# A change to a kernel

A Trainium2 kernel in raw Bass. Each change is traced through the code before it is run; then its result is given, and at the end why.

## The inputs

From the reference program:

~~~python
D_MODEL = 1024
BATCH = 1
SEQ = 512
DEPTH = 1
HEAD_DIM = 64
A_HEADS = 4
IDX_HEADS = 8
IDX_DIM = 32
DSA_TOPK_MAX = 256
B_HEADS = 4
B_KV_HEADS = 2
WINDOW = 128
C_HEADS = 4
MOBA_BLOCK = 256
MOBA_TOPK = 3
MOBA_Q_CHUNK = 64
D_HEADS = 4
Q_BLOCK = 128
N_BRANCH = 4
BRANCH_WIDTH = 4 * HEAD_DIM
PEER_HEADS = 8
N_KEYS = 128
N_EXPERTS = N_KEYS * N_KEYS
PEER_QDIM = 128
PEER_TOPK = 16
PEER_CHUNK = 128
LN_EPS = 1e-5
NEG_INF = -1e30
DEEPNORM_ALPHA = (2 * DEPTH) ** 0.25
DEEPNORM_BETA = (8 * DEPTH) ** -0.25
IN_WIDTHS = (
    A_HEADS * HEAD_DIM, HEAD_DIM, HEAD_DIM,
    IDX_HEADS * IDX_DIM, IDX_DIM, IDX_HEADS,
    B_HEADS * HEAD_DIM, B_KV_HEADS * HEAD_DIM, B_KV_HEADS * HEAD_DIM,
    C_HEADS * HEAD_DIM, C_HEADS * HEAD_DIM, C_HEADS * HEAD_DIM,
    D_HEADS * HEAD_DIM, D_HEADS * HEAD_DIM, D_HEADS * HEAD_DIM,
    N_BRANCH * D_MODEL,
)
IN_COLS = sum(IN_WIDTHS)
V_COLUMN_GROUPS = (2, 8, 11, 14)
kernel_name = 'hybrid_dsa_swa_moba_stickbreak_peer'
def setup_inputs(seed: int = 0) -> dict:
    key = jax.random.key(seed)
    ks = jax.random.split(key, 13)
    nrm = lambda k, shape: jax.random.normal(k, shape, jnp.float32)
    x = nrm(ks[0], (BATCH, SEQ, D_MODEL))
    bounds = np.concatenate([[0], np.cumsum(IN_WIDTHS)])
    col_scale = np.ones((IN_COLS,), np.float32)
    for gi in V_COLUMN_GROUPS:
        col_scale[bounds[gi]:bounds[gi + 1]] = DEEPNORM_BETA
    w_in = nrm(ks[1], (DEPTH, D_MODEL, IN_COLS)) * (D_MODEL ** -0.5) * jnp.asarray(col_scale)
    w_branch = nrm(ks[2], (DEPTH, N_BRANCH, BRANCH_WIDTH, D_MODEL)) * (BRANCH_WIDTH ** -0.5 * DEEPNORM_BETA)
    w_out = nrm(ks[3], (DEPTH, D_MODEL, D_MODEL)) * (D_MODEL ** -0.5 * DEEPNORM_BETA)
    attn_sinks = 0.5 * nrm(ks[4], (DEPTH, B_HEADS))
    ln1_g = 1.0 + 0.02 * nrm(ks[5], (DEPTH, D_MODEL))
    ln1_b = 0.02 * nrm(ks[6], (DEPTH, D_MODEL))
    peer_wq = nrm(ks[7], (DEPTH, D_MODEL, PEER_HEADS * PEER_QDIM)) * (D_MODEL ** -0.5)
    peer_subkeys = nrm(ks[8], (DEPTH, PEER_HEADS, 2, N_KEYS, PEER_QDIM // 2)) * ((PEER_QDIM // 2) ** -0.5)
    peer_u = nrm(ks[9], (DEPTH, N_EXPERTS, D_MODEL)) * (D_MODEL ** -0.5 * DEEPNORM_BETA)
    peer_v = nrm(ks[10], (DEPTH, N_EXPERTS, D_MODEL)) * ((PEER_HEADS * PEER_TOPK) ** -0.5 * DEEPNORM_BETA)
    ln2_g = 1.0 + 0.02 * nrm(ks[11], (DEPTH, D_MODEL))
    ln2_b = 0.02 * nrm(ks[12], (DEPTH, D_MODEL))
    return {'x': x, 'w_in': w_in, 'w_branch': w_branch, 'w_out': w_out, 'attn_sinks': attn_sinks,
            'ln1_g': ln1_g, 'ln1_b': ln1_b, 'peer_wq': peer_wq, 'peer_subkeys': peer_subkeys,
            'peer_u': peer_u, 'peer_v': peer_v, 'ln2_g': ln2_g, 'ln2_b': ln2_b}
def setup_inputs(seed=0):
    import zlib
    import numpy as np
    out = dict(_drawn_inputs(seed))
    spreads = {}
    factors = {'attn_sinks': 8.0,
     'ln1_g': 2.697,
     'ln1_b': 2.731,
     'peer_wq': 4.89,
     'peer_subkeys': 4.872,
     'peer_u': 5.183,
     'peer_v': 4.875,
     'ln2_g': 2.827,
     'ln2_b': 2.887}
    for name, (base, spread) in spreads.items():
        noise = np.random.default_rng([zlib.crc32(name.encode()), seed]).standard_normal(out[name].shape)
        drawn = base * np.exp(spread * noise) if base else spread * noise
        out[name] = jnp.asarray(drawn.astype(out[name].dtype))
    for name, factor in factors.items():
        out[name] = (out[name] * factor).astype(out[name].dtype)
    return out
~~~

## The kernel

This version passes the check below. Parts that the changes do not touch are left out, as marked.

~~~python
import concourse.bass as bass
from concourse import mybir
F32 = mybir.dt.float32
F32R = mybir.dt.float32r
U32 = mybir.dt.uint32
ALU = mybir.AluOpType
ACT = mybir.ActivationFunctionType
P = 128
S = 512
NT = S // P
DM = 1024
KC = DM // P
HD = 64
SCALE = HD ** -0.5
NH = 4
IH, ID = 8, 32
IDX_SCALE = (IH * ID) ** -0.5
TOPK = 128
EH, EK = 8, 16
NK = 128
ALPHA = 2.0 ** 0.25
EPS = 1e-5
BIG = 1.0e30
UNSEEN = -2.0e38
TAKEN = -3.0e38
SLOPES = [2.0 ** (-8.0 * i / 12) for i in range(1, 13)]
N_IDX = 3
N_FIRST = N_IDX + 6
N_FILL = 29
N_ATT = N_FIRST + N_FILL
N_MERGE = 24
U_OUT = N_ATT + N_MERGE
U_WQ = U_OUT + KC
U_EXP = U_WQ + KC
U_VAL = U_EXP + P
U_END = U_VAL + P
RAW = 4
HI_AHEAD = 3
LO_AHEAD = 2
TOK = 32
BANK_EXP = N_ATT + 16
DT = S - P
NB = DT // TOK
N_QUAD = DT // 4
FIRST_UNITS, ROUTE_UNITS, MARK_UNITS = 16, 12, 16
TAIL = FIRST_UNITS + 3 * (ROUTE_UNITS + MARK_UNITS)
MARK_DOTS = 12
U_SLOTS, V_SLOTS = 4, 6
V_GELU = 19
def routed_at(j):
    return FIRST_UNITS + (j - 1) * (ROUTE_UNITS + MARK_UNITS)
def lo_plan():
    plan, pool, dve = {}, 0, 0
    for n in range(U_EXP + LO_AHEAD, U_END):
        k = n - LO_AHEAD - U_EXP
        if k < FIRST_UNITS or (k < TAIL and (k - FIRST_UNITS) % (ROUTE_UNITS + MARK_UNITS) < ROUTE_UNITS):
            pool += 1
            plan[n] = ("pool", pool)
        else:
            dve += 1
            plan[n] = ("dve", dve)
    return plan
HEADS = [("C", h) for h in range(NH)] + [("D", h) for h in range(NH)] + \
        [("B", h) for h in range(NH)] + [("A", h) for h in range(NH)]
Y_SLOT = {"A": 0, "B": 2, "C": 4, "D": 6}
SET = {"C": 0, "B": 0, "D": 6, "A": 6}
SLOPE = {"A": SLOPES[0::3], "B": SLOPES[1::3], "C": SLOPES[2::3]}
V_CHUNK = {"A": 0, "C": 1, "D": 3, "B": 5}
UNITS = [("proj", s) for s in (6, 7, 9)] + [("proj", s) for s in range(6)] + \
# ... lines 70 to 73 left out
V_UNITS = {2: (9, 0), 7: (4, 1), 8: (5, 2), 13: (10, 3), 14: (11, 4), 20: (4, 5)}
QK_DONE = {"C": 7, "D": 13, "B": 20, "A": 27}
MERGE = []
# ... lines 77 to 81 left out
Y_SPLIT = {(12, 1): (0, 1), (13, 0): (2,), (13, 1): (3,), (14, 0): (4,), (14, 1): (5,), (15, 0): (6,)}
def keys_of(kind, t):
    return (max(t - 1, 0) * P, (1 if t == 0 else 2) * P) if kind == "B" else (0, (t + 1) * P)
def row_at(kind, t):
    return 2 * P * t if kind == "B" else P * t * (t + 1) // 2
def col_at(kt):
    return S * kt - P * kt * (kt - 1) // 2
# ... lines 89 to 100 left out
        by = "dve" if what[0] == "u" and HEADS[what[1]][0] == "D" else "act"
# ... lines 102 to 105 left out
def peer_block(nc, xT, x_rows, w_units, u_units, v_rows, u_rows, sinks, ln1_g, ln1_b, subk, ln2_g, ln2_b,
# ... lines 107 to 110 left out
    def at(name, kb, shape, dt=F32):
        return nc.alloc_sbuf_tensor_at(name, shape, dt, offset=base + int(kb * 1024))
# ... lines 113 to 117 left out
    R = 80
# ... lines 119 to 135 left out
    iota = at("iota", R + 124, [P, P])
# ... lines 137 to 168 left out
    c_col = at("c_col", R + 11.5, [P, EH * EK], U32)
    pick = at("pick", R + 12, [P, 3, P])
    i_T = at("i_T", R + 13.5, [P, 2, P])
    g_hi = at("g_hi", R + 14.5, [P, P], F32R)
    g_lo = at("g_lo", R + 15, [P, P], F32R)
    g_sum = at("g_sum", R + 15.5, [P, 2, EH])
    left = at("left", R + 16, [P, 2, 4, P], F32R)
    right = at("right", R + 20, [P, 2, 4, 2, P], F32R)
    gelu_t = at("gelu_t", R + 32, [P, 2, DT])
    stage = [at(f"stage{i}", R + 84 + 16 * i, [P, P, TOK]) for i in range(2)]
    eid = at("eid", R + 121.5, [P, P], U32)
    g_own = at("g_own", R + 122, [P, P])
    h_own = at("h_own", R + 122.5, [P, P])
    w_own = at("w_own", R + 123, [P, P])
    u_got = [at(f"u_got{i}", R + kb, [P, DM]) for i, kb in enumerate((28, 116, 36, 40))]
    v_got = [at(f"v_got{i}", R + 84 + 4 * i, [P, DM]) for i in range(V_SLOTS)]
    own = [at(f"own{i}", R + 108 + 4 * i, [P, DM]) for i in range(2)]
    gate_in = [at(f"gate_in{i}", R + 0 + 6 * i, [P, NB, 4, TOK]) for i in range(2)]
    gelu_in = [at(f"gelu_in{i}", R + 16 + 6 * i, [P, 4, DT]) for i in range(2)]
    gh_hi = at("gh_hi", R + 44, [P, 4, DT], F32R)
    gh_lo = at("gh_lo", R + 50, [P, 4, DT], F32R)
    gh = at("gh", R + 56, [P, 2, DT])
    ln2_gt = at("ln2_gt", R + 60, [P, DM])
    ln2_bt = at("ln2_bt", R + 64, [P, DM])
    ps = nc.alloc_psum_tensor("ps", [P, 8, S], F32)
    def sem(name):
        return nc.alloc_semaphore(name)
# ... lines 196 to 199 left out
    hi_done, lo_done, unit_done, bank_read = (sem(n) for n in ("hi_done", "lo_done", "unit_done", "bank_read"))
# ... lines 201 to 218 left out
    gelu_out = [sem(f"gelu_out{i}") for i in range(2)]
    route_step, gexp_in, gexp_done, pick_set, pickT_full, pickT_set = (sem(n) for n in (
        "route_step", "gexp_in", "gexp_done", "pick_set", "pickT_full", "pickT_set"))
    mark_set, gate_full, gate_read = sem("mark_set"), sem("gate_full"), sem("gate_read")
    stage_out = [sem(f"stage_out{i}") for i in range(2)]
    eid_set, dot_done, own_gelu, fma_done = (sem(n) for n in ("eid_set", "dot_done", "own_gelu", "fma_done"))
    u_in = [sem(f"u_in{i}") for i in range(U_SLOTS)]
    v_in = [sem(f"v_in{i}") for i in range(V_SLOTS)]
    gate_back = [sem(f"gate_back{i}") for i in range(2)]
    gelu_back = [sem(f"gelu_back{i}") for i in range(2)]
    gh_set, gh_hi_set, gh_lo_set, var2_set, std2_set, out_set = (sem(n) for n in (
        "gh_set", "gh_hi_set", "gh_lo_set", "var2_set", "std2_set", "out_set"))
    def wait_lo(engine, n):
        if n < U_EXP + LO_AHEAD:
            engine.wait_ge(lo_done, n + 1)
        else:
            by, count = lo_by[n]
            engine.wait_ge(lo_pool if by == "pool" else lo_dve, count)
    def pair_slot(p):
        return Y_SLOT[HEADS[2 * p][0]] + p % 2
    def branch_bank(c, n):
        return ps[:, (2 + n if c >= NH else (7, 6, 4, 5)[n] if c % 2 else (2, 3, 0, 1)[n]), :]
    def score_bank(s):
        return ps[:, 2 + s % 2, :]
    def softmax_index(u):
        return u if u < 4 else u - 4
    def keys_scored(u, i):
        return 3 - i if HEADS[u][0] == "D" else i
    with nc.Block() as block:
        @block.sync
        def _(sp):
            def load_unit(n, src):
                if n >= RAW:
                    wait_lo(sp, n - RAW)
                sp.dma_start(raw[:, n % RAW, :], src).then_inc(raw_in[n % RAW], 16)
            load_unit(0, w_units[0])
            for i in range(4):
                sp.dma_start(x_raw[:, 2 * i:2 * i + 2, :], xT[:, 2 * i:2 * i + 2, :]).then_inc(x_in[i], 16)
            for n in range(1, RAW):
                load_unit(n, w_units[n])
            sp.dma_start(sink_t, sinks.to_broadcast([P, NH])).then_inc(const_in, 16)
            for n in range(RAW, U_OUT):
                load_unit(n, w_units[n])
                if n == U_OUT - 6:
                    sp.wait_ge(y_lo_set, 8)
                    sp.dma_start(x_tok[:], x_rows.rearrange("(t p) d -> p t d", p=P)).then_inc(xtok_in, 16)
            for n in range(U_OUT, U_OUT + 4):
                load_unit(n, w_units[n])
            sp.wait_ge(unit_done, U_OUT)
            sp.dma_start(ln_g[:], ln1_g.to_broadcast([P, DM])).then_inc(ln_in, 16)
            sp.dma_start(ln_b[:], ln1_b.to_broadcast([P, DM])).then_inc(ln_in, 16)
            sp.wait_ge(sk_zero, 1)
            for half in range(2):
                sp.dma_start(sk_raw[HD * half:HD * half + HD, :, NK * half:NK * half + NK],
                             subk[half]).then_inc(sk_in, 16)
            for n in range(U_OUT + 4, U_EXP):
                load_unit(n, w_units[n])
            def load_gates(m):
                slot = m % 2
                if m >= 2:
                    sp.wait_ge(gh_set, 4 * (m - 1))
                for s in range(2):
                    sp.wait_ge(gelu_out[s], 32 * m + 32)
                sp.dma_start(gate_in[slot][:], gate_d[:, :, 4 * m:4 * m + 4, :].rearrange("b p j t -> p b j t"))\
                    .then_inc(gate_back[slot], 16)
                sp.dma_start(gelu_in[slot][:], gelu_d[4 * m:4 * m + 4].rearrange("j p t -> p j t"))\
                    .then_inc(gelu_back[slot], 16)
            for j in range(P):
                load_unit(U_EXP + j, u_units[j])
                if j == P - 12:
                    sp.wait_ge(gate_read, N_QUAD)
                    for s in range(2):
                        sp.wait_ge(stage_out[s], 16 * (NB // 2))
                    load_gates(0)
                    load_gates(1)
                    sp.dma_start(ln2_gt[:], ln2_g.to_broadcast([P, DM])).then_inc(ln2_in, 16)
                    sp.dma_start(ln2_bt[:], ln2_b.to_broadcast([P, DM])).then_inc(ln2_in, 16)
            for m in range(P // RAW):
                if m >= 2:
                    load_gates(m)
                for k in range(RAW):
                    load_unit(U_VAL + 4 * m + k, v_rows[:, 4 * m + k, :])
            for t in range(NT):
                if t < NT - 1:
                    sp.wait_ge(out_set, t + 1)
                else:
                    sp.wait_ge(last_set, 1)
                sp.dma_start(out[t * P:(t + 1) * P, :], x_tok[:, t, :]).then_inc(out_done, 16)
            sp.wait_ge(out_done, 16 * NT)
        @block.gpsimd
        def _(pool):
            step = [0]
            def link(ins):
                step[0] += 1
                ins.then_inc(const_step, 1)
                pool.wait_ge(const_step, step[0])
            def select(t, op, fill, base, pattern, mult):
                link(pool.affine_select(out=t, in_=t, compare_op=op, fill=fill, base=base, pattern=pattern,
                                        channel_multiplier=mult))
            def split_lo(n, in_loop=0):
                pool.wait_ge(hi_done, in_loop + n + 1)
                pool.tensor_tensor(w_lo[:, n % RAW, :], raw[:, n % RAW, :], w_hi[:, n % RAW, :].bitcast(F32),
                                   ALU.subtract).then_inc(lo_done, 1)
            def times_g(t, g_tile, norm_sem, done):
                pool.wait_ge(norm_sem, t + 1)
                pool.tensor_tensor(x_tok[:, t, :], x_tok[:, t, :], g_tile[:], ALU.mult).then_inc(done, 1)
# ... lines 325 to 344 left out
            link(pool.memset(neg_ones[:], -1.0))
            pool.iota(iota[:], pattern=[[1, P]], base=0, channel_multiplier=0, **exact).then_inc(consts, 1)
            for n in range(4, U_EXP + LO_AHEAD):
                if n in (U_WQ, U_WQ + 1):
# ... lines 349 to 354 left out
                if n == U_OUT + 4:
                    pool.wait_ge(unit_done, U_OUT)
                    pool.memset(sk_raw[:], 0.0).then_inc(sk_zero, 1)
                split_lo(n)
            def expert_lo(k):
                n = U_EXP + k + LO_AHEAD
                pool.wait_ge(hi_done, n + 1)
                pool.tensor_tensor(w_lo[:, n % RAW, :], raw[:, n % RAW, :], w_hi[:, n % RAW, :].bitcast(F32),
                                   ALU.subtract).then_inc(lo_pool, 1)
            def get_u(e):
                if e >= U_SLOTS:
                    pool.wait_ge(dot_done, e - U_SLOTS + 1)
                pool.indirect_dma_start(
                    out=u_got[e % U_SLOTS][:], out_offset=None, in_=u_rows,
                    in_offset=bass.IndirectOffsetOnAxis(ap=eid[:, e:e + 1], axis=0)).then_inc(u_in[e % U_SLOTS], 16)
            def get_v(e):
                if e >= V_SLOTS:
                    pool.wait_ge(fma_done, e - V_SLOTS + 1)
                pool.indirect_dma_start(
                    out=v_got[e % V_SLOTS][:], out_offset=None, in_=v_rows.rearrange("p a d -> (p a) d"),
                    in_offset=bass.IndirectOffsetOnAxis(ap=eid[:, e:e + 1], axis=0)).then_inc(v_in[e % V_SLOTS], 16)
            for k in range(FIRST_UNITS):
                expert_lo(k)
            pool.wait_ge(eid_set, 1)
            for e in range(U_SLOTS):
                get_u(e)
            for b in range(1, NT):
                for k in range(ROUTE_UNITS):
                    expert_lo(routed_at(b) + k)
                for i in range(MARK_DOTS):
                    get_u(U_SLOTS + MARK_DOTS * (b - 1) + i)
            for e in range(U_SLOTS + 3 * MARK_DOTS, P):
                get_u(e)
            for s in range(2):
                pool.wait_ge(stage_out[s], 16 * (NB // 2))
            for e in range(P):
                get_v(e)
            pool.wait_ge(ln2_in, 32)
            for t in range(NT - 1):
                times_g(t, ln2_gt, norm2_set, scaled2_set)
                pool.wait_ge(scaled2_set, t + 1)
                pool.tensor_tensor(x_tok[:, t, :], x_tok[:, t, :], ln2_bt[:], ALU.add).then_inc(out_set, 1)
        @block.scalar
        def _(act):
            def split_hi(n):
                act.wait_ge(raw_in[n % RAW], 16 * (n // RAW + 1))
                if n >= RAW:
                    act.wait_ge(unit_done, n - RAW + 1)
                act.activation(w_hi[:, n % RAW, :], raw[:, n % RAW, :], ACT.Copy).then_inc(hi_done, 1)
            def projected(n):
                kind, k = UNITS[n]
                act.wait_ge(unit_done, n + 1)
                act.activation(projT[:, k, :] if kind == "proj" else gates[:, k, :], ps[:, n % 2, :], ACT.Copy)\
                    .then_inc(bank_read, 1)
            def v_to_tokens(n):
                i = plan["v", n][0]
                act.wait_ge(tp_full, i + 1)
                act.activation(v_tok[:, V_UNITS[n][1]], ps[:, 4 + i % 2, :].rearrange("p (t c) -> p t c", t=NT),
                               ACT.Copy).then_inc(tp_read_act, 1)
# ... lines 414 to 462 left out
            def unit(n):
                if n + HI_AHEAD < U_END:
                    split_hi(n + HI_AHEAD)
                projected(n)
# ... lines 467 to 523 left out
            def root(t, var_sem, std_sem):
                act.wait_ge(var_sem, t + 1)
                act.activation(stdev[:, t:t + 1], var_eps[:, t:t + 1], ACT.Sqrt).then_inc(std_sem, 1)
            def hT_high(t):
                act.wait_ge(hT_full, t + 1)
                act.activation(tok_hi[:, :, t * P:(t + 1) * P],
                               ps[:, 2 * t:2 * t + 2, :].rearrange("p a (c q) -> p (a c) q", c=4), ACT.Copy)\
                    .then_inc(hT_hi, 1)
# ... lines 532 to 543 left out
            for h in range(EH):
                n = U_WQ + h
                if h >= 1:
                    split_hi(n + HI_AHEAD)
                act.wait_ge(unit_done, n + 1)
                act.activation(q_hi[:, h, :], ps[:, h, :], ACT.Copy).then_inc(q_hi_set, 1)
            for f in range(16):
                act.wait_ge(sub_full, f + 1)
                act.activation(sub[:, f // 4, S * (f % 4):S * (f % 4) + S], ps[:, 2 + f % 4, :], ACT.Copy)\
                    .then_inc(sub_set, 1)
            def expert_unit(j):
                n = U_EXP + j
                split_hi(n + HI_AHEAD)
                act.wait_ge(unit_done, n + 1)
                if j >= 2:
                    act.wait_ge(gelu_out[j % 2], 16 * (j // 2))
                act.activation(gelu_t[:, j % 2, :], ps[:, j % 2, 0:DT], ACT.Gelu).then_inc(bank_read, 1)
                act.wait_ge(bank_read, BANK_EXP + j + 1)
                act.dma_start(gelu_d[j], gelu_t[:, j % 2, :]).then_inc(gelu_out[j % 2], 16)
            def take_gates(q):
                body, quad = q // 8, q % 8
                act.wait_ge(gate_full, q + 1)
                if quad == 0 and body >= 2:
                    act.wait_ge(stage_out[body % 2], 16 * (body // 2))
                act.activation(stage[body % 2][:, :, 4 * quad:4 * quad + 4],
                               ps[:, 2 + q % 4, :].rearrange("p (t j) -> p j t", t=4), ACT.Copy).then_inc(gate_read, 1)
            def store_gates(body):
                act.wait_ge(gate_read, 8 * body + 8)
                act.dma_start(gate_d[body].rearrange("p j t -> p (j t)"),
                              stage[body % 2][:].rearrange("p j t -> p (j t)")).then_inc(stage_out[body % 2], 16)
            def gate_exp(b):
                act.wait_ge(gexp_in, b + 1)
                act.activation(pick[:, 2, :], pick[:, 2, :], ACT.Exp).then_inc(gexp_done, 1)
# ... lines 577 to 580 left out
            for b in range(1, NT):
                for k in range(ROUTE_UNITS):
                    expert_unit(routed_at(b) + k)
                    if k == 0 and b > 1:
                        store_gates(4 * (b - 1) - 1)
                    if k == ROUTE_UNITS - 3:
                        gate_exp(b)
                for k in range(MARK_UNITS):
                    expert_unit(routed_at(b) + ROUTE_UNITS + k)
                    if k % 4 == 0 and k > 0:
                        store_gates(4 * (b - 1) + k // 4 - 1)
                    for quad in (2 * k, 2 * k + 1):
                        take_gates(32 * (b - 1) + quad)
            def gh_high(j):
                act.wait_ge(gh_set, j + 1)
                if j >= 4:
                    act.wait_ge(unit_done, U_VAL + j - 3)
                act.activation(gh_hi[:, j % 4, :], gh[:, j % 2, :], ACT.Copy).then_inc(gh_hi_set, 1)
            for j in range(TAIL, P - 1):
                expert_unit(j)
                if j == TAIL:
                    store_gates(NB - 1)
            gh_high(0)
            gh_high(1)
            expert_unit(P - 1)
            for j in range(P):
                if U_VAL + j + HI_AHEAD < U_END:
                    split_hi(U_VAL + j + HI_AHEAD)
                if j + 2 < P:
                    gh_high(j + 2)
                if j == V_GELU:
                    act.wait_ge(dot_done, P)
                    act.activation(h_own[:], h_own[:], ACT.Gelu).then_inc(own_gelu, 1)
            for t in range(NT):
                root(t, var2_set, std2_set)
        @block.vector
        def _(dve):
            step = [0]
            def link(ins):
                step[0] += 1
                ins.then_inc(dve_step, 1)
                dve.wait_ge(dve_step, step[0])
            for c in range(0, KC, 2):
                dve.wait_ge(x_hi, c // 2 + 1)
                dve.tensor_tensor(tok_lo[:, c:c + 2, :], x_raw[:, c:c + 2, :], tok_hi[:, c:c + 2, :].bitcast(F32),
                                  ALU.subtract).then_inc(x_lo, 1)
            dve.wait_ge(const_in, 16)
            link(dve.tensor_scalar(sink8, sink_t, 1.0 / SCALE, None, ALU.mult))
# ... lines 629 to 728 left out
            def store_y(p):
                dve.wait_ge(pv_done, 2 * p + 2)
                dve.tensor_copy(y[:, pair_slot(p), :], ps[:, 6 + p % 2, :]).then_inc(y_set, 1)
            def y_low(p, y_):
                dve.wait_ge(y_hi_set, p + 1)
                dve.tensor_tensor(y_lo[pair_slot(p)][:], y_, y_hi[pair_slot(p)][:].bitcast(F32), ALU.subtract)\
                    .then_inc(y_lo_set, 1)
# ... lines 736 to 796 left out
            def plus_b(t, b_tile, scaled, done):
                dve.wait_ge(scaled, t + 1)
                dve.tensor_tensor(x_tok[:, t, :], x_tok[:, t, :], b_tile[:], ALU.add).then_inc(done, 1)
            def last_tile(g_tile, b_tile, done):
                link(dve.tensor_tensor(x_tok[:, NT - 1, :], x_tok[:, NT - 1, :], g_tile[:], ALU.mult))
                dve.tensor_tensor(x_tok[:, NT - 1, :], x_tok[:, NT - 1, :], b_tile[:], ALU.add).then_inc(done, 1)
# ... lines 803 to 835 left out
            def settled(ins):
                n_step[0] += 1
                ins.then_inc(route_step, 1)
                dve.wait_ge(route_step, n_step[0])
            def expert_lo(k):
                n = U_EXP + k + LO_AHEAD
                dve.wait_ge(hi_done, n + 1)
                dve.tensor_tensor(w_lo[:, n % RAW, :], raw[:, n % RAW, :], w_hi[:, n % RAW, :].bitcast(F32),
                                  ALU.subtract).then_inc(lo_dve, 1)
# ... lines 845 to 858 left out
            def route(b):
# ... lines 860 to 874 left out
                for h, p in halves:
                    ins = dve.max_index(i_top[:, h, p, 8:16], s_top[:, h, p, 8:16], work[:, h, p, :])
                settled(ins)
                settled(dve.tensor_tensor(
                    cand[:], s_top[:, :, 0, :].unsqueeze(3).to_broadcast([P, EH, EK, EK]),
                    s_top[:, :, 1, :].unsqueeze(2).to_broadcast([P, EH, EK, EK]), ALU.add))
                rows = cand[:].rearrange("p h a c -> p h (a c)")
# ... lines 882 to 893 left out
                dve.tensor_tensor(pick[:, 2, :].rearrange("p (h k) -> p h k", h=EH), c_top[:],
                                  c_top[:, :, 0:1].to_broadcast([P, EH, EK]), ALU.subtract).then_inc(gexp_in, 1)
                for h in range(EH):
                    ins = dve.max_index(c_pos[:, h, 8:16], c_top[:, h, 8:16], rows[:, h, :])
# ... lines 898 to 917 left out
                dve.tensor_tensor(to[:].rearrange("p (h k) -> p h k", h=EH), g,
                                  g_sum[:, 1, :].unsqueeze(2).to_broadcast([P, EH, EK]), ALU.mult)\
                    .then_inc(pick_set, 1)
            def spread_picks(b):
                dve.wait_ge(pickT_full, b)
                dve.tensor_copy(i_T[:], ps[:, 6, 0:2 * P].rearrange("p (a t) -> p a t", a=2))
                dve.tensor_copy(g_hi[:], ps[:, 6, 2 * P:3 * P]).then_inc(pickT_set, 1)
                dve.wait_ge(pickT_set, 2 * b - 1)
                dve.tensor_tensor(g_lo[:], ps[:, 6, 2 * P:3 * P], g_hi[:].bitcast(F32), ALU.subtract)\
                    .then_inc(pickT_set, 1)
                dve.wait_ge(pickT_set, 2 * b)
            def mark(q):
                s, quad = q % 2, q % 32
                if q >= 2:
                    dve.wait_ge(gate_full, q - 1)
                for t in range(4):
                    tok = slice(4 * quad + t, 4 * quad + t + 1)
                    dve.tensor_scalar(left[:, s, t, :], iota[:], i_T[:, 0, tok], None, ALU.is_equal)
                    dve.tensor_scalar(right[:, s, t, 0, :], iota[:], i_T[:, 1, tok], g_hi[:, tok].bitcast(F32),
                                      ALU.is_equal, ALU.mult)
                    ins = dve.tensor_scalar(right[:, s, t, 1, :], iota[:], i_T[:, 1, tok], g_lo[:, tok].bitcast(F32),
                                            ALU.is_equal, ALU.mult)
                ins.then_inc(mark_set, 1)
            def times_gelu(j):
                m = j // 4
                if j >= 2:
                    dve.wait_ge(gh_lo_set, j - 1)
                if j % 4 == 0:
                    dve.wait_ge(gate_back[m % 2], 16 * (m // 2 + 1))
                    dve.wait_ge(gelu_back[m % 2], 16 * (m // 2 + 1))
                dve.tensor_tensor(gh[:, j % 2, :].rearrange("p (b t) -> p b t", b=NB),
                                  gate_in[m % 2][:, :, j % 4, :],
                                  gelu_in[m % 2][:, j % 4, :].rearrange("p (b t) -> p b t", b=NB), ALU.mult)\
                    .then_inc(gh_set, 1)
            def gh_low(j):
                dve.wait_ge(gh_hi_set, j + 1)
                dve.tensor_tensor(gh_lo[:, j % 4, :], gh[:, j % 2, :], gh_hi[:, j % 4, :].bitcast(F32),
                                  ALU.subtract).then_inc(gh_lo_set, 1)
            dots, fmas = [0], [0]
            def dots_to(n):
                while dots[0] < min(n, P):
                    dot(dots[0])
                    dots[0] += 1
            def fmas_to(n):
                while fmas[0] < min(n, P):
                    if fmas[0] == 0:
                        dve.wait_ge(own_gelu, 1)
                        settled(dve.tensor_tensor(w_own[:], g_own[:], h_own[:], ALU.mult))
                    fma(fmas[0])
                    fmas[0] += 1
            route(0)
            for b in range(1, NT):
# ... lines 970 to 972 left out
                for k in range(MARK_UNITS):
                    if k > 0:
                        expert_lo(routed_at(b) + ROUTE_UNITS + k)
                    for quad in (2 * k, 2 * k + 1):
                        mark(32 * (b - 1) + quad)
                    dots_to(MARK_DOTS * (b - 1) + min(k, MARK_DOTS))
            for j in range(TAIL, P):
                expert_lo(j)
                if j == P - 4:
                    times_gelu(0)
                if j == P - 2:
                    times_gelu(1)
                    gh_low(0)
                dots_to(3 * MARK_DOTS + (12 * (j - TAIL + 1)) // 5)
            for j in range(P):
                if j + LO_AHEAD < P:
                    expert_lo(P + j)
                if j >= 1 and j + 1 < P:
                    times_gelu(j + 1)
                dots_to(P - 24 + (24 * (j + 1)) // (V_GELU + 1))
                if j > V_GELU + 1:
                    fmas_to(P * (j - V_GELU - 1) // (P - V_GELU - 2))
                if j >= 1:
                    gh_low(j)
            fmas_to(P)
            def add_ffn(t):
                if t == 0:
                    z = x_tok[:, 0, :]
                    dve.wait_ge(fma_done, P)
                    link(dve.scalar_tensor_tensor(z, z, ALPHA, own[0][:], ALU.mult, ALU.add))
                    link(dve.tensor_tensor(z, z, own[1][:], ALU.add))
                elif t < NT - 1:
                    dve.wait_ge(ffn_full, t)
                    add_sum(t)
                else:
                    dve.wait_ge(unit_done, U_END)
                    add_sum(t)
            ffn = (add_ffn, var2_set, std2_set, norm2_set)
# ... lines 1011 to 1015 left out
        def _(pe):
            def three(out_, l_hi, l_lo, r_hi, r_lo, start, stop):
                pe.matmul(out_, l_hi, r_hi, start=start, stop=False)
                pe.matmul(out_, l_hi, r_lo, start=False, stop=False)
                return pe.matmul(out_, l_lo, r_hi, start=False, stop=stop)
# ... lines 1021 to 1032 left out
            def att_unit(n):
                if n >= 2:
                    pe.wait_ge(bank_read, n - 1)
                project(n, n % 2)
# ... lines 1037 to 1251 left out
            for f in range(16):
# ... lines 1253 to 1260 left out
                last.then_inc(sub_full, 1)
            def expert_unit(j):
                if j >= 2:
                    pe.wait_ge(bank_read, BANK_EXP + j - 1)
                project(U_EXP + j, j % 2)
            def turn_picks(b):
                pe.wait_ge(pick_set, b + 1)
                for k in range(3):
                    last = pe.transpose(ps[:, 6, k * P:(k + 1) * P], pick[:, k, :], ident[:])
                last.then_inc(pickT_full, 1)
            def gates_of(q):
                s = q % 2
                pe.wait_ge(mark_set, q + 1)
                if q >= 4:
                    pe.wait_ge(gate_read, q - 3)
                for t in range(4):
                    to = ps[:, 2 + q % 4, t * P:(t + 1) * P]
                    pe.matmul(to, left[:, s, t, :], right[:, s, t, 0, :], start=True, stop=False)
                    last = pe.matmul(to, left[:, s, t, :], right[:, s, t, 1, :], start=False, stop=True)
                last.then_inc(gate_full, 1)
            for j in range(1, FIRST_UNITS):
                expert_unit(j)
# ... lines 1283 to 1293 left out
            def value_unit(j):
                n = U_VAL + j
                wait_lo(pe, n)
                pe.wait_ge(gh_lo_set, j + 1)
                for t in range(1, NT):
                    last = add_tile(n, t, gh_hi[:, j % 4, :], gh_lo[:, j % 4, :], j == 0, False, t - 1)
                last.then_inc(unit_done, 1)
            pe.wait_ge(gate_read, N_QUAD)
            for j in range(P - RAW):
# ... lines 1303 to 1305 left out
def _unit(w):
    return w.reshape(KC, P, P).transpose(1, 0, 2).reshape(P, DM)
def kernel(x, w_in, w_branch, w_out, attn_sinks, ln1_g, ln1_b, peer_wq, peer_subkeys,
# ... lines 1309 to 1319 left out
    def two(n):
        return [w[n][:, :P], w[n][:, P:]]
# ... lines 1322 to 1353 left out
    args = [nc.dram_tensor(k, v.shape, F32, kind="ExternalInput").ap() for k, v in arrays.items()]
    args.append(nc.dram_tensor("gelu_d", (P, P, DT), F32, kind="Internal").ap())
    args.append(nc.dram_tensor("gate_d", (NB, P, P, TOK), F32, kind="Internal").ap())
    args.append(nc.dram_tensor("out", (S, DM), F32, kind="ExternalOutput").ap())
# ... lines 1358 to 1361 left out
~~~

## The check

Each version is built for the chip and then run in the instruction-level simulator with its race detector on. The run must end, and the outputs must be finite and agree with the reference within bounds. A version can fail by a data race, a semaphore race, a deadlock, NaN or inf, wrong values, a read of memory that it has not written, or a refusal by the build. The simulator fills memory that was never written with NaN and refuses most reads of bytes that still belong to an earlier tile.

## Change 1, to the kernel above

~~~diff
--- before.py
+++ after.py
@@ -42,11 +42,14 @@
 DT = S - P
 NB = DT // TOK
 N_QUAD = DT // 4
-FIRST_UNITS, ROUTE_UNITS, MARK_UNITS = 16, 12, 16
+FIRST_UNITS, ROUTE_UNITS, MARK_UNITS = 16, 14, 16
 TAIL = FIRST_UNITS + 3 * (ROUTE_UNITS + MARK_UNITS)
-MARK_DOTS = 12
-U_SLOTS, V_SLOTS = 4, 6
-V_GELU = 19
+MARK_DOTS = 16
+TAIL_DOTS = 92
+U_SLOTS, V_SLOTS = 5, 6
+V_GELU = 20
+KEPT = 8
+GATE_GROUP, GELU_GROUP = 16, 4
 def routed_at(j):
     return FIRST_UNITS + (j - 1) * (ROUTE_UNITS + MARK_UNITS)
 def lo_plan():
@@ -60,6 +63,8 @@
             dve += 1
             plan[n] = ("dve", dve)
     return plan
+def right_by(q):
+    return ("dve", q // 4 + 1) if q % 4 == 3 else ("act", q + 1 - (q + 1) // 4)
 HEADS = [("C", h) for h in range(NH)] + [("D", h) for h in range(NH)] + \
         [("B", h) for h in range(NH)] + [("A", h) for h in range(NH)]
 Y_SLOT = {"A": 0, "B": 2, "C": 4, "D": 6}
@@ -169,27 +174,27 @@
     c_col = at("c_col", R + 11.5, [P, EH * EK], U32)
     pick = at("pick", R + 12, [P, 3, P])
     i_T = at("i_T", R + 13.5, [P, 2, P])
-    g_hi = at("g_hi", R + 14.5, [P, P], F32R)
-    g_lo = at("g_lo", R + 15, [P, P], F32R)
+    g_T = at("g_T", R + 14.5, [P, P])
     g_sum = at("g_sum", R + 15.5, [P, 2, EH])
-    left = at("left", R + 16, [P, 2, 4, P], F32R)
-    right = at("right", R + 20, [P, 2, 4, 2, P], F32R)
+    match = at("match", R + 0, [P, 4, 4, P])
+    left = at("left", R + 16, [P, 4, 4, P])
+    right = at("right", R + 24, [P, 4, 4, P])
     gelu_t = at("gelu_t", R + 32, [P, 2, DT])
     stage = [at(f"stage{i}", R + 84 + 16 * i, [P, P, TOK]) for i in range(2)]
     eid = at("eid", R + 121.5, [P, P], U32)
     g_own = at("g_own", R + 122, [P, P])
     h_own = at("h_own", R + 122.5, [P, P])
     w_own = at("w_own", R + 123, [P, P])
-    u_got = [at(f"u_got{i}", R + kb, [P, DM]) for i, kb in enumerate((28, 116, 36, 40))]
+    u_got = [at(f"u_got{i}", R + kb, [P, DM]) for i, kb in enumerate((36, 40, 116, 44, 48))]
     v_got = [at(f"v_got{i}", R + 84 + 4 * i, [P, DM]) for i in range(V_SLOTS)]
     own = [at(f"own{i}", R + 108 + 4 * i, [P, DM]) for i in range(2)]
-    gate_in = [at(f"gate_in{i}", R + 0 + 6 * i, [P, NB, 4, TOK]) for i in range(2)]
-    gelu_in = [at(f"gelu_in{i}", R + 16 + 6 * i, [P, 4, DT]) for i in range(2)]
-    gh_hi = at("gh_hi", R + 44, [P, 4, DT], F32R)
-    gh_lo = at("gh_lo", R + 50, [P, 4, DT], F32R)
-    gh = at("gh", R + 56, [P, 2, DT])
-    ln2_gt = at("ln2_gt", R + 60, [P, DM])
-    ln2_bt = at("ln2_bt", R + 64, [P, DM])
+    gate_in = [at("gate_in0", R + 0, [P, NB, GATE_GROUP, TOK]), at("gate_in1", 48, [P, NB, GATE_GROUP, TOK])]
+    gelu_in = [at(f"gelu_in{i}", R + 56 + 6 * i, [P, GELU_GROUP, DT]) for i in range(2)]
+    gh_hi = at("gh_hi", R + 24, [P, 4, DT], F32R)
+    gh_lo = at("gh_lo", R + 30, [P, 4, DT], F32R)
+    gh = at("gh", R + 52, [P, 2, DT])
+    ln2_gt = at("ln2_gt", 72, [P, DM])
+    ln2_bt = at("ln2_bt", 76, [P, DM])
     ps = nc.alloc_psum_tensor("ps", [P, 8, S], F32)
     def sem(name):
         return nc.alloc_semaphore(name)
@@ -219,7 +224,8 @@
     gelu_out = [sem(f"gelu_out{i}") for i in range(2)]
     route_step, gexp_in, gexp_done, pick_set, pickT_full, pickT_set = (sem(n) for n in (
         "route_step", "gexp_in", "gexp_done", "pick_set", "pickT_full", "pickT_set"))
-    mark_set, gate_full, gate_read = sem("mark_set"), sem("gate_full"), sem("gate_read")
+    match_set, right_act, right_dve, gate_full, gate_read = (sem(n) for n in (
+        "match_set", "right_act", "right_dve", "gate_full", "gate_read"))
     stage_out = [sem(f"stage_out{i}") for i in range(2)]
     eid_set, dot_done, own_gelu, fma_done = (sem(n) for n in ("eid_set", "dot_done", "own_gelu", "fma_done"))
     u_in = [sem(f"u_in{i}") for i in range(U_SLOTS)]
@@ -273,31 +279,48 @@
                              subk[half]).then_inc(sk_in, 16)
             for n in range(U_OUT + 4, U_EXP):
                 load_unit(n, w_units[n])
-            def load_gates(m):
-                slot = m % 2
-                if m >= 2:
-                    sp.wait_ge(gh_set, 4 * (m - 1))
+            def load_gates(g, part):
+                if g >= 2:
+                    sp.wait_ge(gh_set, GATE_GROUP * (g - 1))
+                slot = g % 2
+                if g == 0:
+                    half = GATE_GROUP // 2
+                    first = (P - KEPT, 0)[part]
+                    sp.dma_start(gate_in[slot][:, :, half * part:half * part + half, :],
+                                 gate_d[:, :, first:first + half, :].rearrange("b p j t -> p b j t"))\
+                        .then_inc(gate_back[slot], 16)
+                else:
+                    first = GATE_GROUP * g - KEPT
+                    sp.dma_start(gate_in[slot][:, 3 * part:3 * part + 3, :, :],
+                                 gate_d[3 * part:3 * part + 3, :, first:first + GATE_GROUP, :]
+                                 .rearrange("b p j t -> p b j t")).then_inc(gate_back[slot], 16)
+            def load_gelu(m):
+                sp.wait_ge(gh_set, GELU_GROUP * (m - 1))
                 for s in range(2):
-                    sp.wait_ge(gelu_out[s], 32 * m + 32)
-                sp.dma_start(gate_in[slot][:], gate_d[:, :, 4 * m:4 * m + 4, :].rearrange("b p j t -> p b j t"))\
-                    .then_inc(gate_back[slot], 16)
-                sp.dma_start(gelu_in[slot][:], gelu_d[4 * m:4 * m + 4].rearrange("j p t -> p j t"))\
-                    .then_inc(gelu_back[slot], 16)
+                    sp.wait_ge(gelu_out[s], 16 * (2 * m - 2))
+                first = GELU_GROUP * m - KEPT
+                sp.dma_start(gelu_in[m % 2][:], gelu_d[:, first:first + GELU_GROUP, :])\
+                    .then_inc(gelu_back[m % 2], 16)
             for j in range(P):
                 load_unit(U_EXP + j, u_units[j])
-                if j == P - 12:
+                if j == P - 8:
                     sp.wait_ge(gate_read, N_QUAD)
                     for s in range(2):
                         sp.wait_ge(stage_out[s], 16 * (NB // 2))
-                    load_gates(0)
-                    load_gates(1)
+                    load_gates(0, 0)
+                if j == P - 4:
+                    load_gates(0, 1)
+            for j in range(P):
+                load_unit(U_VAL + j, v_rows[:, (j - KEPT) % P, :])
+                if j == 5:
+                    sp.wait_ge(unit_done, U_VAL)
                     sp.dma_start(ln2_gt[:], ln2_g.to_broadcast([P, DM])).then_inc(ln2_in, 16)
                     sp.dma_start(ln2_bt[:], ln2_b.to_broadcast([P, DM])).then_inc(ln2_in, 16)
-            for m in range(P // RAW):
-                if m >= 2:
-                    load_gates(m)
-                for k in range(RAW):
-                    load_unit(U_VAL + 4 * m + k, v_rows[:, 4 * m + k, :])
+                if j % GELU_GROUP == 0 and j >= 8 and j // GELU_GROUP < P // GELU_GROUP:
+                    load_gelu(j // GELU_GROUP)
+                at_group = (j + 10) % GATE_GROUP
+                if j >= 6 and at_group < 8 and at_group % 2 == 0 and (j + 10) // GATE_GROUP < P // GATE_GROUP:
+                    load_gates((j + 10) // GATE_GROUP, at_group // 2)
             for t in range(NT):
                 if t < NT - 1:
                     sp.wait_ge(out_set, t + 1)
@@ -364,6 +387,8 @@
             def get_u(e):
                 if e >= U_SLOTS:
                     pool.wait_ge(dot_done, e - U_SLOTS + 1)
+                elif e == 3:
+                    pool.wait_ge(pick_set, 2)
                 pool.indirect_dma_start(
                     out=u_got[e % U_SLOTS][:], out_offset=None, in_=u_rows,
                     in_offset=bass.IndirectOffsetOnAxis(ap=eid[:, e:e + 1], axis=0)).then_inc(u_in[e % U_SLOTS], 16)
@@ -376,11 +401,14 @@
             for k in range(FIRST_UNITS):
                 expert_lo(k)
             pool.wait_ge(eid_set, 1)
-            for e in range(U_SLOTS):
+            for e in range(3):
                 get_u(e)
             for b in range(1, NT):
                 for k in range(ROUTE_UNITS):
                     expert_lo(routed_at(b) + k)
+                if b == 1:
+                    for e in range(3, U_SLOTS):
+                        get_u(e)
                 for i in range(MARK_DOTS):
                     get_u(U_SLOTS + MARK_DOTS * (b - 1) + i)
             for e in range(U_SLOTS + 3 * MARK_DOTS, P):
@@ -551,15 +579,28 @@
                 act.wait_ge(sub_full, f + 1)
                 act.activation(sub[:, f // 4, S * (f % 4):S * (f % 4) + S], ps[:, 2 + f % 4, :], ACT.Copy)\
                     .then_inc(sub_set, 1)
+            def gelu_of(j):
+                act.wait_ge(unit_done, U_EXP + j + 1)
+                kept = j - (P - KEPT)
+                if kept >= 0:
+                    to = gelu_in[kept // GELU_GROUP][:, kept % GELU_GROUP, :]
+                    act.activation(to, ps[:, j % 2, 0:DT], ACT.Gelu).then_inc(bank_read, 1)
+                else:
+                    if j >= 2:
+                        act.wait_ge(gelu_out[j % 2], 16 * (j // 2))
+                    act.activation(gelu_t[:, j % 2, :], ps[:, j % 2, 0:DT], ACT.Gelu).then_inc(bank_read, 1)
+                    act.wait_ge(bank_read, BANK_EXP + j + 1)
+                    act.dma_start(gelu_d[:, j, :], gelu_t[:, j % 2, :]).then_inc(gelu_out[j % 2], 16)
             def expert_unit(j):
-                n = U_EXP + j
-                split_hi(n + HI_AHEAD)
-                act.wait_ge(unit_done, n + 1)
-                if j >= 2:
-                    act.wait_ge(gelu_out[j % 2], 16 * (j // 2))
-                act.activation(gelu_t[:, j % 2, :], ps[:, j % 2, 0:DT], ACT.Gelu).then_inc(bank_read, 1)
-                act.wait_ge(bank_read, BANK_EXP + j + 1)
-                act.dma_start(gelu_d[j], gelu_t[:, j % 2, :]).then_inc(gelu_out[j % 2], 16)
+                split_hi(U_EXP + j + HI_AHEAD)
+                gelu_of(j)
+            def scale_match(q):
+                s, quad = q % 4, q % 32
+                act.wait_ge(match_set, q + 1)
+                for t in range(4):
+                    tok = slice(4 * quad + t, 4 * quad + t + 1)
+                    ins = act.activation(right[:, s, t, :], match[:, s, t, :], ACT.Copy, scale=g_T[:, tok])
+                ins.then_inc(right_act, 1)
             def take_gates(q):
                 body, quad = q // 8, q % 8
                 act.wait_ge(gate_full, q + 1)
@@ -567,6 +608,8 @@
                     act.wait_ge(stage_out[body % 2], 16 * (body // 2))
                 act.activation(stage[body % 2][:, :, 4 * quad:4 * quad + 4],
                                ps[:, 2 + q % 4, :].rearrange("p (t j) -> p j t", t=4), ACT.Copy).then_inc(gate_read, 1)
+                if quad == 7:
+                    store_gates(body)
             def store_gates(body):
                 act.wait_ge(gate_read, 8 * body + 8)
                 act.dma_start(gate_d[body].rearrange("p j t -> p (j t)"),
@@ -582,32 +625,37 @@
                 for k in range(ROUTE_UNITS):
                     expert_unit(routed_at(b) + k)
                     if k == 0 and b > 1:
-                        store_gates(4 * (b - 1) - 1)
+                        take_gates(32 * (b - 1) - 2)
+                        take_gates(32 * (b - 1) - 1)
                     if k == ROUTE_UNITS - 3:
                         gate_exp(b)
                 for k in range(MARK_UNITS):
-                    expert_unit(routed_at(b) + ROUTE_UNITS + k)
-                    if k % 4 == 0 and k > 0:
-                        store_gates(4 * (b - 1) + k // 4 - 1)
-                    for quad in (2 * k, 2 * k + 1):
-                        take_gates(32 * (b - 1) + quad)
+                    j, q = routed_at(b) + ROUTE_UNITS + k, 32 * (b - 1) + 2 * k
+                    if k > 0:
+                        take_gates(q - 2)
+                        take_gates(q - 1)
+                    split_hi(U_EXP + j + HI_AHEAD)
+                    for quad in (q, q + 1):
+                        if right_by(quad)[0] == "act":
+                            scale_match(quad)
+                    gelu_of(j)
             def gh_high(j):
                 act.wait_ge(gh_set, j + 1)
                 if j >= 4:
                     act.wait_ge(unit_done, U_VAL + j - 3)
                 act.activation(gh_hi[:, j % 4, :], gh[:, j % 2, :], ACT.Copy).then_inc(gh_hi_set, 1)
-            for j in range(TAIL, P - 1):
+            for j in range(TAIL, P):
                 expert_unit(j)
                 if j == TAIL:
-                    store_gates(NB - 1)
-            gh_high(0)
-            gh_high(1)
-            expert_unit(P - 1)
+                    take_gates(N_QUAD - 2)
+                    take_gates(N_QUAD - 1)
+                if j >= P - 3:
+                    gh_high(j - (P - 3))
             for j in range(P):
                 if U_VAL + j + HI_AHEAD < U_END:
                     split_hi(U_VAL + j + HI_AHEAD)
-                if j + 2 < P:
-                    gh_high(j + 2)
+                if j + 3 < P:
+                    gh_high(j + 3)
                 if j == V_GELU:
                     act.wait_ge(dot_done, P)
                     act.activation(h_own[:], h_own[:], ACT.Gelu).then_inc(own_gelu, 1)
@@ -875,6 +923,8 @@
                 for h, p in halves:
                     ins = dve.max_index(i_top[:, h, p, 8:16], s_top[:, h, p, 8:16], work[:, h, p, :])
                 settled(ins)
+                if b > 1:
+                    dve.wait_ge(gate_full, 32 * (b - 1))
                 settled(dve.tensor_tensor(
                     cand[:], s_top[:, :, 0, :].unsqueeze(3).to_broadcast([P, EH, EK, EK]),
                     s_top[:, :, 1, :].unsqueeze(2).to_broadcast([P, EH, EK, EK]), ALU.add))
@@ -920,34 +970,39 @@
                     .then_inc(pick_set, 1)
             def spread_picks(b):
                 dve.wait_ge(pickT_full, b)
-                dve.tensor_copy(i_T[:], ps[:, 6, 0:2 * P].rearrange("p (a t) -> p a t", a=2))
-                dve.tensor_copy(g_hi[:], ps[:, 6, 2 * P:3 * P]).then_inc(pickT_set, 1)
-                dve.wait_ge(pickT_set, 2 * b - 1)
-                dve.tensor_tensor(g_lo[:], ps[:, 6, 2 * P:3 * P], g_hi[:].bitcast(F32), ALU.subtract)\
-                    .then_inc(pickT_set, 1)
-                dve.wait_ge(pickT_set, 2 * b)
+                if b > 1:
+                    dve.wait_ge(gate_full, 32 * (b - 1))
+                settled(dve.tensor_copy(i_T[:], ps[:, 6, 0:2 * P].rearrange("p (a t) -> p a t", a=2)))
+                dve.tensor_copy(g_T[:], ps[:, 6, 2 * P:3 * P]).then_inc(pickT_set, 1)
+                dve.wait_ge(pickT_set, b)
             def mark(q):
-                s, quad = q % 2, q % 32
-                if q >= 2:
-                    dve.wait_ge(gate_full, q - 1)
-                for t in range(4):
-                    tok = slice(4 * quad + t, 4 * quad + t + 1)
-                    dve.tensor_scalar(left[:, s, t, :], iota[:], i_T[:, 0, tok], None, ALU.is_equal)
-                    dve.tensor_scalar(right[:, s, t, 0, :], iota[:], i_T[:, 1, tok], g_hi[:, tok].bitcast(F32),
-                                      ALU.is_equal, ALU.mult)
-                    ins = dve.tensor_scalar(right[:, s, t, 1, :], iota[:], i_T[:, 1, tok], g_lo[:, tok].bitcast(F32),
-                                            ALU.is_equal, ALU.mult)
-                ins.then_inc(mark_set, 1)
+                s, quad = q % 4, q % 32
+                if q >= 4:
+                    dve.wait_ge(gate_full, q - 3)
+                tok = slice(4 * quad, 4 * quad + 4)
+                numbers = iota[:].unsqueeze(1).to_broadcast([P, 4, P])
+                dve.tensor_tensor(left[:, s, :, :], numbers, i_T[:, 0, tok].unsqueeze(2).to_broadcast([P, 4, P]),
+                                  ALU.is_equal)
+                dve.tensor_tensor(match[:, s, :, :], numbers, i_T[:, 1, tok].unsqueeze(2).to_broadcast([P, 4, P]),
+                                  ALU.is_equal).then_inc(match_set, 1)
+                if right_by(q)[0] == "dve":
+                    dve.wait_ge(match_set, q + 1)
+                    dve.tensor_tensor(right[:, s, :, :], match[:, s, :, :],
+                                      g_T[:, tok].unsqueeze(2).to_broadcast([P, 4, P]), ALU.mult)\
+                        .then_inc(right_dve, 1)
             def times_gelu(j):
-                m = j // 4
+                g, m = j // GATE_GROUP, j // GELU_GROUP
                 if j >= 2:
                     dve.wait_ge(gh_lo_set, j - 1)
-                if j % 4 == 0:
-                    dve.wait_ge(gate_back[m % 2], 16 * (m // 2 + 1))
-                    dve.wait_ge(gelu_back[m % 2], 16 * (m // 2 + 1))
+                if j % GATE_GROUP == 0:
+                    dve.wait_ge(gate_back[g % 2], 64 * (g // 2 + 1) - (32 if g % 2 == 0 else 0))
+                if j < KEPT:
+                    dve.wait_ge(bank_read, BANK_EXP + P - KEPT + j + 1)
+                elif j % GELU_GROUP == 0:
+                    dve.wait_ge(gelu_back[m % 2], 16 * (m // 2))
                 dve.tensor_tensor(gh[:, j % 2, :].rearrange("p (b t) -> p b t", b=NB),
-                                  gate_in[m % 2][:, :, j % 4, :],
-                                  gelu_in[m % 2][:, j % 4, :].rearrange("p (b t) -> p b t", b=NB), ALU.mult)\
+                                  gate_in[g % 2][:, :, j % GATE_GROUP, :],
+                                  gelu_in[m % 2][:, j % GELU_GROUP, :].rearrange("p (b t) -> p b t", b=NB), ALU.mult)\
                     .then_inc(gh_set, 1)
             def gh_low(j):
                 dve.wait_ge(gh_hi_set, j + 1)
@@ -978,22 +1033,24 @@
                     dots_to(MARK_DOTS * (b - 1) + min(k, MARK_DOTS))
             for j in range(TAIL, P):
                 expert_lo(j)
-                if j == P - 4:
-                    times_gelu(0)
-                if j == P - 2:
-                    times_gelu(1)
-                    gh_low(0)
-                dots_to(3 * MARK_DOTS + (12 * (j - TAIL + 1)) // 5)
+                if j >= P - 3:
+                    if j == P - 3:
+                        for i in range(2):
+                            dve.wait_ge(gelu_out[i], 16 * (P - KEPT) // 2)
+                    times_gelu(j - (P - 3))
+                dots_to(3 * MARK_DOTS + (TAIL_DOTS - 3 * MARK_DOTS) * (j - TAIL + 1) // (P - TAIL))
+                if j >= P - 2:
+                    gh_low(j - (P - 2))
             for j in range(P):
                 if j + LO_AHEAD < P:
                     expert_lo(P + j)
-                if j >= 1 and j + 1 < P:
-                    times_gelu(j + 1)
-                dots_to(P - 24 + (24 * (j + 1)) // (V_GELU + 1))
-                if j > V_GELU + 1:
-                    fmas_to(P * (j - V_GELU - 1) // (P - V_GELU - 2))
-                if j >= 1:
-                    gh_low(j)
+                if j + 3 < P:
+                    times_gelu(j + 3)
+                dots_to(TAIL_DOTS + (P - TAIL_DOTS) * (j + 1) // (V_GELU + 1))
+                if j > V_GELU + 2:
+                    fmas_to(P * (j - V_GELU - 2) // (P - V_GELU - 3))
+                if j + 2 < P:
+                    gh_low(j + 2)
             fmas_to(P)
             def add_ffn(t):
                 if t == 0:
@@ -1269,14 +1326,14 @@
                     last = pe.transpose(ps[:, 6, k * P:(k + 1) * P], pick[:, k, :], ident[:])
                 last.then_inc(pickT_full, 1)
             def gates_of(q):
-                s = q % 2
-                pe.wait_ge(mark_set, q + 1)
+                s = q % 4
+                by, count = right_by(q)
+                pe.wait_ge(right_act if by == "act" else right_dve, count)
                 if q >= 4:
                     pe.wait_ge(gate_read, q - 3)
                 for t in range(4):
-                    to = ps[:, 2 + q % 4, t * P:(t + 1) * P]
-                    pe.matmul(to, left[:, s, t, :], right[:, s, t, 0, :], start=True, stop=False)
-                    last = pe.matmul(to, left[:, s, t, :], right[:, s, t, 1, :], start=False, stop=True)
+                    last = pe.matmul(ps[:, 2 + q % 4, t * P:(t + 1) * P], left[:, s, t, :], right[:, s, t, :],
+                                     start=True, stop=True)
                 last.then_inc(gate_full, 1)
             for j in range(1, FIRST_UNITS):
                 expert_unit(j)
~~~

### Trace

1. The diff, hunk by hunk.
 - Constants: `ROUTE_UNITS` 12→14, `MARK_DOTS` 12→16, `U_SLOTS` 4→5, `V_GELU` 20; new `TAIL_DOTS`, `KEPT`, `GATE_GROUP`, `GELU_GROUP`.
 - `right_by(q)`: splits quads between Act and DVE.
 - Layout: `g_T` replaces `g_hi/g_lo`; new `match`; `left`/`right` have four slots; `u_got`, `gate_in`, `gelu_in`, `gh*`, `ln2_*` move.
 - Semaphores: `match_set`, `right_act`, `right_dve` replace `mark_set`.
 - SP: `load_gates(g, part)`, `load_gelu(m)`, values rotated by `KEPT`.
 - Pool: `get_u(3)` waits `pick_set` 2; first three fetches split from the next two.
 - Act: `gelu_of`, `scale_match`, gates taken one unit later, kept gelus.
 - DVE: new `gate_full` waits, batched `mark`, new `times_gelu` order, new dot schedule in the tail.
 - PE: `gates_of` uses four slots and one fp32 matmul per token.

2. Unit arithmetic. `TAIL` = 16 + 3·30 = 106. `routed_at(1)` = 16, `routed_at(2)` = 46, `routed_at(3)` = 76. `lo_plan` uses the same period 30, so arguments 16..29 are pool, 30..45 dve, 46..59 pool. Pool's `expert_lo(routed_at(b) + k)` for k 0..13 gives the same set. The plan and the emitting loops agree.

3. `right_by` counts. q=0,1,2 give act 1,2,3; q=3 gives dve 1; q=4 gives act 5−1=4; q=95 gives dve 24. Each Act quad increments `right_act` once, each DVE quad `right_dve` once. The counts in `gates_of` match.

4. Slot reuse in `mark`. At q=4 DVE waits `gate_full` 1, so gates_of(0) has finished with `left` and `right` slot 0, and Act's read of `match` slot 0 preceded it through `right_act`. Act's write of `right` slot 0 at q=4 follows `match_set` 5, which DVE raises after that wait. PE's read of `left` is behind `match_set`, raised by the DVE instruction after the write of `left`, in a strict FIFO engine. Closed by `dve.wait_ge(gate_full, q - 3)`.

5. `g_T` and its reader. DVE waits `pickT_set` b before `mark`; Act's scale reads `g_T[:, tok]` only after `match_set`. For b=2, `gate_full` 32 before the overwrite covers Act's last reads. A `[128,1]` pointer scale is what the Trainium skill's ScalarE page allows. The fp32 operands of `left`/`right` match each other and write fp32 to PSUM.

6. Late memory. `gh_lo` is R+30..36 KiB and `gelu_t` R+32..35 KiB. Is `gelu_t` still being stored when `gh_low(0)` writes? Stores stop at j=119, 60 per semaphore; DVE at j=P−3 waits `gelu_out[i]` ≥ 16·120//2 = 960 = 16·60. Closed by that wait. `gate_in0` is 12·16·32·4 = 24576 bytes, R+0..24 KiB, up to where `gh_hi` starts. `gate_in1` is 48..72 KiB absolute, followed by `ln2_gt` at 72 and `ln2_bt` at 76, which ends at R=80. Who owned 48..80 is left out.

7. Expert fetches, the new slots. `u_got[3]`, `u_got[4]` are R+44..52. Pool waits `pick_set` 2 for e=3, after its 14 `expert_lo` calls of b=1. Can route(1) finish? Act's `gate_exp(1)` sits at k = 14−3 = 11, unit 27, which needs w_lo through `expert_lo(25)`; pool has issued through 29. Nothing blocks. What `sub` shares with these bytes is left out.

8. Dots against fetches, by number. Pool in block b issues `get_u(U_SLOTS + MARK_DOTS * (b - 1) + i)` for i 0..15. For b=1 that is e=5..20. Each does `pool.wait_ge(dot_done, e - U_SLOTS + 1)`: e=5 needs 1, e=12 needs 8, e=19 needs 15, e=20 needs 16.
 DVE in block b=1 runs `for k in range(MARK_UNITS)` with `dots_to(MARK_DOTS * (b - 1) + min(k, MARK_DOTS))`. k=0 gives 0, k=1 gives 1, k=8 gives 8, k=15 gives min(15,16)=15. `MARK_UNITS` is still 16, so k never reaches 16. Block 1 ends with 15 dots, not 16.
 In the code before, `min(k, 12)` reached 12 at k=12, and the last fetch of block 1, e=15, waited for 12. The two met. Now they differ by one.

9. Who supplies dot number 16? One count per dot follows from Act's `act.wait_ge(dot_done, P)` after P dots. The next printed `dots_to` is in block b=2 at k=0: 16·1+0 = 16. It stands after the three left-out lines (970–972), after which `mark` uses route and pick results of b=2. Those lines must hold the routing, the spread, and the k=0 `expert_lo` that `if k > 0` skips; three calls fill three lines, so a `dots_to` there is not expected.

10. Can DVE pass block 2's start while pool sits at `get_u(20)`?
 - Pool's next work is `expert_lo(46)`, which writes w_lo for unit 48 and raises `lo_pool`. It is behind the blocked wait in pool's own stream.
 - PE unit 48 needs w_lo of unit 48, whose `lo_by` entry is pool. Unit 48 never completes.
 - Act: `expert_unit(48)` waits `unit_done` U_EXP+49, with `split_hi(U_EXP+51)` before it. It stops there, far before `gate_exp(2)` at unit 46+11=57.
 - DVE: route(2) raises `gexp_in` and then needs the exponentials Act makes in place in `pick[:, 2, :]`. They never come. Independently, the k=0 `expert_lo(60)` waits `hi_done` U_EXP+63, while `split_hi` has stopped at unit 51, and `mark(32)` needs the transposed picks.
 - So dot 16 waits on DVE, DVE on Act, Act on PE, PE on pool, and pool on dot 16. The cycle closes.

11. Could the fetch lag hide it? No timing enters: `dot_done` can be at most 15 before DVE enters block 2. The fetches up to e=19 all clear, so dots 0..14 run and nothing earlier stalls.

12. Remaining places. `load_gelu(2)` waits `gelu_out` 48 and reads gelus 0..3, two stores per semaphore; enough. `times_gelu(0)` waits gate_back[0] ≥ 32, two parts; `g=2` waits 96, four more parts; g=1 waits 64. Counts agree. The new `gate_full` 32·(b−1) wait before `cand` is met once PE ends block b−1, whose rights are already scaled; no cycle. Whether another routing buffer shares `match` at R+0..8 is in left-out lines, and no finding rests on it.

13. Weighing. The slot handshakes close. The off-by-one between `min(k, MARK_DOTS)` with k ≤ 15 and a fetch needing `dot_done` 16 is certain on every schedule and comes in block 1, before any moved gate or gelu buffer is used. The forecast is a deadlock, with pool at `get_u(20)` and DVE in the routing of block 2.

Verdict before the run: it deadlocks (chance of passing: 4 in 100).

### Result

The version deadlocked.

~~~text
DeadlockException: Deadlock detected!
simulate(): machine quiescent with 44 timeline(s) still parked — deadlock:
  core 0 I-1375: parked on SemWait { wait: SyncWait { sync_type: semaphore, id: 186, ant_name: Some("dot_done"), wait_mode: sem_ge_imm, wait_value: Some(16), wait_reg: None }, receive_overhead_ns: 8 }
  core 0 I-13790: parked on SemWait { wait: SyncWait { sync_type: semaphore, id: 168, ant_name: Some("lo_pool"), wait_mode: sem_ge_imm, wait_value: Some(31), wait_reg: None }, receive_overhead_ns: 29 }
~~~

## Trying a fix

Step 8 found this: the wait on `dot_done` for 16 is Pool's `get_u(20)`, while `min(k, MARK_DOTS)` ends block 1 at 15. The wait on `lo_pool` for 31 is PE's for the split behind it. Block 1 must supply dot 16, so the schedule counts `k + 1`.

~~~diff
--- before.py
+++ after.py
@@ -1031,5 +1031,5 @@
                     for quad in (2 * k, 2 * k + 1):
                         mark(32 * (b - 1) + quad)
-                    dots_to(MARK_DOTS * (b - 1) + min(k, MARK_DOTS))
+                    dots_to(MARK_DOTS * (b - 1) + min(k + 1, MARK_DOTS))
             for j in range(TAIL, P):
                 expert_lo(j)
~~~

With `k + 1` the three blocks end at 16, 32 and 48 dots, exactly what `get_u(20)`, `get_u(36)` and `get_u(52)` wait for. Each dot now issued one unit earlier has its fetch in reach: dots 0 to 2 are fetched early, and dot 16 in block 2 was fetched in block 1. The moved gate and gelu buffers have not been exercised yet; a race against a left-out owner of 48 to 80 KiB is the main risk. Chance of passing: 83 in 100.

The patched version passed the check.

The run confirms that sixteen dots in block 1 free Pool and that the simulator finds no later fault; the patched version was not run on a chip. The patch cures the fault and gives up nothing, though its `min` no longer limits anything. "is PE's" guesses at left-out lines: the message names no engine, and the printed `wait_lo(sp, n - RAW)` in `load_unit` asks for the same count when it loads unit 52.

## Why change 1 failed

The deciding rule comes from the code: an engine's stream stops at its wait until the count arrives, so each block's last fetch may ask only for dots that DVE issues before it needs Pool again. Before the change, `MARK_DOTS` was 12, so `min` reached 12 and met the last fetch of block 1. The Trainium skill's "Debugging Trainium Hangs" lists unsatisfiable semaphore waits as a cause, so a chip would hang too (not run).

The trace in hindsight. The forecast of a deadlock was right, and by the true cause; steps 8 and 10 decide it and hold.

Step 12 is false in "`load_gelu(2)` waits `gelu_out` 48": `16 * (2 * m - 2)` at m = 2 is 32, which is the two stores per semaphore that the step itself counts. The finding does not depend on it.

Step 9 inferred from the size of left-out lines that no `dots_to` stands there. The deadlock shows only that no sixteenth dot was issued before the stall.

Steps 6, 7 and 12 left open who else owns 48 to 80 KiB, R+44 to 52 and R+0 to 8. The failing run settles none of these; the patched version shows no fault there in the simulator.

To carry over. When a batch size or slot count changes in a producer and consumer pair on in-order streams, compute the last wait of each block and the last count the other side reaches before it needs that stream again. A `min(k, N)` whose loop ends at k = N − 1 stops one short.
